# A change to a kernel

A Trainium2 kernel in raw Bass. Each change is traced through the code before it is run; then its result is given, and at the end why.

## The inputs

From the reference program:

~~~python
D_MODEL = 1024
BATCH = 1
SEQ = 512
DEPTH = 1
POOL_WIDTH = D_MODEL // 2
POOL_WINDOWS = (2, 4, 8, 16)
N_POOL_GROUPS = len(POOL_WINDOWS)
POOL_GROUP = POOL_WIDTH // N_POOL_GROUPS
HEAD_DIM = 64
N_HEADS = (D_MODEL // 2) // HEAD_DIM
N_KV = 2
HEADS_PER_KV = N_HEADS // N_KV
Q_WIDTH = N_HEADS * HEAD_DIM
KV_WIDTH = N_KV * HEAD_DIM
CMP_STRIDE = 16
CMP_BLOCK = 2 * CMP_STRIDE
CMP_HIDDEN = 4 * HEAD_DIM
SLC_BLOCK = 64
N_SELECT = 16
WINDOW = 512
Q_BLOCK = SLC_BLOCK
ALIBI_MAX = 8.0
MIX_SIZES = (POOL_WIDTH, Q_WIDTH, KV_WIDTH, KV_WIDTH, KV_WIDTH, KV_WIDTH, KV_WIDTH, KV_WIDTH, 3 * N_HEADS, 2 * D_MODEL)
MIX_IN = sum(MIX_SIZES)
V_SLOTS = (3, 5, 7)
D_FF = 2816
ALPHA = (2.0 * DEPTH) ** 0.25
BETA = (8.0 * DEPTH) ** -0.25
LN_EPS = 1e-5
NEG = -1e30
FORCE = 1e9
kernel_name = 'hybrid_pool_nsa_macaron_block'
~~~

The reference program's inputs, by name, type and shape:

~~~text
x: float32 [1, 512, 1024]
c: float32 [1, 1024]
ln_in_g: float32 [1024]
ln_in_b: float32 [1024]
w_ada: float32 [1, 1024, 9216]
b_ada: float32 [1, 9216]
ffn1_w_in: float32 [1, 1024, 5632]
ffn1_w_out: float32 [1, 2816, 1024]
ln1_g: float32 [1, 1024]
ln1_b: float32 [1, 1024]
w_mix_in: float32 [1, 1024, 3864]
pool_w: float32 [1, 4, 128, 128]
pool_scale: float32 [1, 512]
cmp_pos_k: float32 [1, 32, 64]
cmp_k_w1: float32 [1, 2048, 256]
cmp_k_w2: float32 [1, 256, 64]
cmp_pos_v: float32 [1, 32, 64]
cmp_v_w1: float32 [1, 2048, 256]
cmp_v_w2: float32 [1, 256, 64]
w_branch_a: float32 [1, 512, 1024]
w_branch_b: float32 [1, 512, 1024]
w_mix_out: float32 [1, 1024, 1024]
ln2_g: float32 [1, 1024]
ln2_b: float32 [1, 1024]
ffn2_w_in: float32 [1, 1024, 5632]
ffn2_w_out: float32 [1, 2816, 1024]
ln3_g: float32 [1, 1024]
ln3_b: float32 [1, 1024]
~~~

## The kernel

This version passes the check below. Parts that the changes do not touch are left out, as marked.

~~~python
import math
from contextlib import ExitStack
import numpy as np
import concourse.bass as bass
from concourse import mybir
F32 = mybir.dt.float32
F32R = mybir.dt.float32r
ALU = mybir.AluOpType
ACT = mybir.ActivationFunctionType
AX = mybir.AxisListType
P = 128
D = 1024
T = 512
KT = D // P
TT = T // P
F = 2816
FT = F // P
HEADS, HEAD = 8, 64
# ... lines 19 to 21 left out
N_CMP = T // STRIDE - 1
# ... lines 23 to 27 left out
NEG = -1e30
# ... lines 29 to 32 left out
IN_PANELS = 2 * FT
# ... lines 34 to 44 left out
C_BADA, C_LNG, C_LNB, C_PSCALE, C_C = 0, 72, 104, 136, 140
N_COLS = 148
LNS = 4
P_OFF = [0, 128, 384, 768]
P_LEN = 1280
PAIR_UNITS = [(j, br) for j in range(HPG) for br in range(2)]
NPU = len(PAIR_UNITS)
TURNS = [(0, (0, 1)), (1, (0, 1)), (2, (0,)), (2, (1,)), (3, (0,)), (3, (1,))]
TURN_BANK = [4, 5, 7]
PT_T = 3 * P
# ... lines 55 to 64 stand in the diff
O_X = SBUF_BASE
O_HHI = O_X + 4 * KT * T
O_HLO = O_HHI + 4 * KT * T
O_RAW = O_HLO + 4 * KT * T
O_WHI = O_RAW + 2 * 4096
O_WLO = O_WHI + 4 * 4096
O_ADARAW = O_WLO + 4 * 4096
O_ACC = O_ADARAW + 3 * 2048
O_SCR = O_ACC + 3 * 4096
O_REGION = O_SCR + 4 * 2048
O_CONST = O_REGION + 2 * FT * 4 * T
def need(eng, sem, value):
    if not isinstance(value, int) or value > 0:
        eng.wait_ge(sem, value)
def build(nc, xT, cols, ada_w, ada1, ffn_in, ffn_out, mix_w, pool_w, branch_w, mixout_w,
          w1, w2, pos, ident_in, dist_in, cbias_in, cmask_in, icnt_in, out):
    with ExitStack() as ctx:
        def at(name, shape, offset, dt=F32):
            return nc.alloc_sbuf_tensor_at(name, shape, dt, offset=offset)
        ctx.enter_context(nc.sbuf_tensor("whole", [P, 53200], F32))
        X = at("X", [P, KT, T], O_X)
        h_hi = at("h_hi", [P, KT, T], O_HHI, F32R)
# ... lines 87 to 89 left out
        w_lo = at("w_lo", [P, 4, 1024], O_WLO, F32R)
        ada_raw = at("ada_raw", [P, 3, 512], O_ADARAW)
        acc = at("acc", [P, 3, 1024], O_ACC)
        scr = at("scr", [P, 4, T], O_SCR)
        hbuf = at("hbuf", [P, KT, T], O_REGION + 20480)
        act_hi = at("act_hi", [P, FT, T], O_REGION, F32R)
        act_lo = at("act_lo", [P, FT, T], O_REGION + FT * 2048, F32R)
        ada_first = [at(f"ada_first{k}", [P, KT, 2 * P], O_REGION + (8192 * k if k < 2 else 20480 + 8192 * k))
# ... lines 98 to 104 stand in the diff
        qT = at("qT", [P, 4, T], R)
        kT = at("kT", [P, 2, T], R + 8192)
        V = at("V", [P, 2, TT, P], R + 12288)
        vT = at("vT", [P, 2, T], R + 16384)
        w1v = at("w1v", [P, PAIRS, 256], R)
        blocks = at("blocks", [P, 4, PAIRS // 2, 64], R + 20480)
        PT = at("PT", [P, 2, 2, PT_LEN], O_ADARAW)
        Pr = at("Pr", [P, 2, 2, P_LEN], R + 20480)
        pads = at("pads", [P, 4, 528], R + 30720)
        hidden = at("hidden", [P, 4, 64], R + 39168)
        cbias = at("cbias", [P, TT, HEADS, N_CMP], R + 40960)
        PcT = at("PcT", [P, GROUPS, T], R + 40960)
        dist = at("dist", [P, T], R + 45056)
        abias = [at("abias0", [P, 2, T], R + 47104), at("abias1", [P, 2, T], R + 16384)]
        Pc = at("Pc", [P, TT, HEADS, CPAD], R + 51200)
        cmask = at("cmask", [P, TT, CPAD], R + 55296)
        G = at("G", [P, TT, 24], R + 55808)
        nmax = at("nmax", [P, 64], R + 56192)
        psumv = at("psumv", [P, 64], R + 56448)
        pscl = at("pscl", [P, 64], R + 56704)
        cst = at("cst", [P, 3, 32], R + 56960)
        pool_hi = at("pool_hi", [P, 4, T], R + 57344, F32R)
        pool_lo = at("pool_lo", [P, 4, T], R + 65536, F32R)
        o_hi = at("o_hi", [P, 4, T], R + 73728, F32R)
        o_lo = at("o_lo", [P, 4, T], R + 81920, F32R)
        w1k = at("w1k", [P, PAIRS, 256], R + 73728)
        mixed_hi = at("mixed_hi", [P, KT, T], R, F32R)
        mixed_lo = at("mixed_lo", [P, KT, T], R + 16384, F32R)
        tab = at("tab", [P, 2, 2, T], R + 32768)
# ... lines 134 to 139 left out
        mod = at("mod", [P, 6, 8], o + 2432)
# ... lines 141 to 145 left out
        st = at("st", [P, 8, TT], o + 4352)
        colp = at("colp", [P, 24], o + 4480)
        assert o + 4576 <= 229344
        psum = ctx.enter_context(nc.psum_tensor("psum", [P, 8, T], F32))
        def bank(n, w=T):
            return psum[:, n, 0:w]
        def sem(name):
            return ctx.enter_context(nc.semaphore(name))
# ... lines 154 to 177 left out
        stats_small = sem("stats_small")
        rows_made = sem("rows_made")
        rows_ready = sem("rows_ready")
        rows_copied = sem("rows_copied")
# ... lines 182 to 188 left out
        first_cols = sem("first_cols")
        first_mod = sem("first_mod")
# ... lines 191 to 197 left out
        scaled = sem("scaled")
        xhat_done = sem("xhat_done")
        h_made = sem("h_made")
        h_hi_done = sem("h_hi_done")
# ... lines 202 to 206 left out
        hidden_made = sem("hidden_made")
# ... lines 208 to 254 left out
        N_ADA = {1: 6, "mix": 6, 2: 2}
        ADA_CHUNK = {1: 2, "mix": 5, 2: 8}
        ADA_SLOT = {1: [0, 0, 0], "mix": [16, 16, 16], 2: [32, 32, 32]}
        def ada_slot_count(phase, step, q):
            per = 2 if N_ADA[phase] == 6 else 1
# ... lines 260 to 265 left out
        def _(sp):
# ... lines 267 to 269 left out
            def ada_unit(phase, step, q):
                u = ADA_BASE[phase] + N_ADA[phase] * step + q
                need(sp, ada_used, u - (2 if N_ADA[phase] == 6 else 1))
                col = (ADA_CHUNK[phase] + q // 2) * 1024 + (q % 2) * 512
                sp.dma_start(ada_raw[:, q % 3, :], ada_w[step, :, col:col + 512]).then_inc(
                    ada_landed[q % 3], 16)
            def feed_forward(n):
                base = in_base(n)
                def step(it, with_ada, with_panels=True):
                    for j in range(4):
# ... lines 280 to 282 left out
                        if with_ada:
                            per = N_ADA[n]
# ... lines 285 to 304 left out
            for i in range(4):
                sp.dma_start(X[:, 2 * i:2 * i + 2, :], xT[:, 2 * i:2 * i + 2, :]).then_inc(
# ... lines 307 to 338 left out
            for i, m in enumerate(LAST_ORDER):
                sp.wait_ge(x_scaled, 8 * 3 + i + 1)
                sp.dma_start(out[m, :, :], X[:, m, :]).then_inc(out_stored, 16)
            sp.wait_ge(out_stored, 16 * KT)
        @block.gpsimd
        def _(gp):
            gp.memset(ones[:, :], 1.0).then_inc(memset_done, 1)
            gp.memset(cpad[:, :, :], 0.0).then_inc(memset_done, 1)
            def split(p, slot):
                gp.wait_ge(split_hi, p + 1)
                gp.tensor_tensor(w_lo[:, slot, :], raw[:, slot % 2, :], w_hi[:, slot, :].bitcast(F32),
                                 ALU.subtract).then_inc(split_done, 1)
# ... lines 351 to 378 left out
            for L, end in ((1, B_MIX), (2, B_FFN2)):
# ... lines 380 to 397 left out
                for m in range(KT):
                    gp.wait_ge(h_hi_done, 8 * L + m + 1)
                    gp.tensor_tensor(h_lo[:, m, :], hbuf[:, m, :], h_hi[:, m, :].bitcast(F32),
                                     ALU.subtract).then_inc(h_split, 1)
            splits(start, N_PANELS)
            gp.wait_ge(z_done, 8 * 3)
            for m in range(POOL_NORM, KT):
                gp.wait_ge(rows_copied, 2 * 1 + 1)
                gp.tensor_tensor(X[:, m, :], X[:, m, :], scr[:, 2, :], ALU.mult).then_inc(pool_scaled, 1)
                gp.wait_ge(rows_copied, 2 * 1 + 2)
                gp.wait_ge(pool_scaled, m - POOL_NORM + 1)
                gp.tensor_tensor(X[:, m, :], X[:, m, :], scr[:, 3, :], ALU.subtract).then_inc(xhat_pool, 1)
        @block.tensor
        def _(pe):
# ... lines 412 to 416 left out
            def panel_over_h(p, wslot, b, h_wait=None):
                pe.wait_ge(split_done, p + 1)
                for k in range(KT):
                    if h_wait is not None:
                        pe.wait_ge(h_split, h_wait + k + 1)
                    ins = product(bank(b), wslot, k, h_hi[:, k, :], h_lo[:, k, :], k == 0, k == KT - 1)
                ins.then_inc(panels_used, 1)
            def turn_modulation(s, b, taken):
                need(pe, ada_taken, taken)
                for m in range(8):
                    ins = pe.transpose(psum[:, b + m // 4, (m % 4) * P:(m % 4) * P + P],
# ... lines 428 to 449 stand in the diff
                for m in range(KT):
                    if m % 2 == 0:
                        pe.wait_ge(x_landed[m // 2], 16)
                    q = 32 * (m % 2)
                    pe.matmul(psum[q:q + 32, 0, :], ones[:, 0:32], X[:, m, :], start=(m < 2), stop=(m >= 6))
                    pe.wait_ge(x_squared if m % 2 else sq_done, m // 2 + 1)
# ... lines 456 to 461 stand in the diff
                    ins = pe.matmul(psum[:, 1, 2 * t:2 * t + 2], sqsum[:, t * P:(t + 1) * P], pick[:, :],
                                    start=True, stop=True)
                ins.then_inc(x_stats, 1)
# ... lines 465 to 471 stand in the diff
                for i, added in enumerate((s_added, q_added)):
                    pe.wait_ge(added, 7 * L)
                    for t in range(TT):
                        ins = pe.transpose(psum[:, 6 + i, t * P:(t + 1) * P],
                                           scr[:, i, t * P:(t + 1) * P], ident[:, :])
                    ins.then_inc(stats_ready, 1)
                for i in range(2):
                    pe.wait_ge(rows_made, 2 * L - 1 + i)
# ... lines 480 to 488 stand in the diff
                for i in range(FIRST * KT):
                    k, m = divmod(i, FIRST)
                    if m == 0:
                        if n == 1 and k + AHEAD < KT:
                            first_modulation_rows(k + AHEAD)
# ... lines 494 to 506 stand in the diff
                pe.wait_ge(ada_used, ADA_BASE[n] + 8 * N_ADA[n])
                zb = 0 if n == 1 else 16
                ada0 = 0 if n == 1 else 6
                def out_tiles(it):
                    for m4 in range(4):
                        m = 4 * it + m4
                        if it == 0 and m4 < N_ADA[n] // 2:
                            turn_modulation(m4, 6, ada0 + m4)
                        if not isinstance(it, int) or m >= 2:
                            pe.wait_ge(z_done, zb + m - 1)
                        k = 0
                        for j, kn in enumerate(OUT_SPLIT):
                            i = 3 * m4 + j
                            pe.wait_ge(split_done, ob + 12 * it + i + 1)
                            if it == 0 and m4 == 0:
                                pe.wait_ge(act_split, cb + k + kn)
                            for kk in range(kn):
                                ins = product(bank(4 + m4 % 2), i % 4, kk, act_hi[:, k, :],
                                              act_lo[:, k, :], k == 0, k == FT - 1)
                                k += 1
                            ins.then_inc(panels_used, 1)
                out_tiles(0)
                out_tiles(1)
                pe.wait_ge(ada_taken, ada0 + N_ADA[n] // 2)
                norm_stats(1 if n == 1 else 3)
# ... lines 532 to 543 stand in the diff
                n = MIX8.index(name)
                b = n % 2
                if n in (2, 3):
                    pe.wait_ge(kv_blocks, 4 * (n - 1))
                if n > 3:
                    pe.wait_ge(act_evac, n - 3)
                p = pidx[name]
                panel_over_h(p, p % 4, b, h_wait)
            k8_panel("kc", 8)
# ... lines 553 to 556 left out
            for kv in range(2):
                for i in range(PAIRS):
                    half = i // 8
                    ins = pe.matmul(psum[0:CROWS, 2, 256 * kv:256 * kv + 256],
# ... lines 561 to 565 left out
            for n in range(4):
                ins = pe.transpose(psum[:, 3, 64 * n:64 * n + CROWS], scr[0:CROWS, 0, P * n:P * n + P],
# ... lines 568 to 733 left out
            pe.wait_ge(ada_used, ADA_BASE["mix"] + 8 * N_ADA["mix"])
            for m in range(KT):
# ... lines 736 to 741 left out
                for k in range(KT):
                    if m == 0:
                        pe.wait_ge(br_split, k + 1)
                    ins = product(bank(m % 2), p % 4, k, mixed_hi[:, k, :], mixed_lo[:, k, :],
# ... lines 746 to 751 left out
        def _(act):
            chain = [0]
            def link(ins):
                chain[0] += 1
                ins.then_inc(act_chain, 1)
                act.wait_ge(act_chain, chain[0])
            def split(p, slot, filled):
                act.wait_ge(raw_landed[slot % 2], 16 * filled)
                need(act, panels_used, p - 3)
                act.activation(w_hi[:, slot, :], raw[:, slot % 2, :], ACT.Copy).then_inc(split_hi, 1)
            todo = [0]
            def split_before(used):
                while todo[0] < min(used + 3, N_PANELS):
                    p = todo[0]
                    split(p, p % 4, p // 2 + 1)
                    todo[0] += 1
            def wait_used(used):
                split_before(used)
                act.wait_ge(panels_used, used)
            def square(L, m):
                act.wait_ge(z_done, 8 * (L - 1) + m + 1)
                if m >= 2:
                    act.wait_ge(q_added, 7 * (L - 1) + max(m - 2, 1))
# ... lines 775 to 797 stand in the diff
                    def make_h(m):
                        act.wait_ge(xhat_done, 8 * L + m + 1)
                        if L == 0:
                            act.wait_ge(first_mod, m + 1)
# ... lines 802 to 812 stand in the diff
                                first_row(m + AHEAD)
                            for p in FIRST_SPLITS[m]:
                                split(p, p % 4, p // 2 + 1)
                                todo[0] += 1
                            if m + 1 < KT:
                                make_h(m + 1)
                                make_hi(m + 1)
                        else:
                            if m and m + 1 < KT:
                                make_h(m + 1)
                            make_hi(m)
                            if m == 0:
                                make_h(1)
                if L == 0:
                    act.wait_ge(mod_ready, 1)
                for m in range(KT) if L < 3 else LAST_ORDER:
                    if L == 3 and m >= POOL_NORM:
                        act.wait_ge(xhat_pool, m - POOL_NORM + 1)
                    else:
                        act.wait_ge(xhat_done, 8 * L + m + 1)
                    act.activation(X[:, m, :], X[:, m, :], ACT.Identity,
                                   bias=mod[:, 3, m:m + 1], scale=mod[:, 2, m:m + 1]).then_inc(x_scaled, 1)
            def feed_forward(n):
                base, cb = in_base(n), chunk_base(n)
                def chunk(it, c2, b=None):
                    c = 2 * it + c2
                    if not (isinstance(c, int) and c == 0):
                        act.wait_ge(hidden_made, cb + c)
                        act.activation(act_hi[:, c - 1, :] if isinstance(c, int) else
                                       act_hi[:, bass.ds(c - 1, 1), :].rearrange("p o t -> p (o t)"),
                                       scr[:, 1 - c2, :], ACT.Copy).then_inc(act_hi_done, 1)
                    if b is None:
                        split(base + 2 * c + 3, (2 * c2 + 3) % 4, base // 2 + c + 2)
                        act.wait_ge(panels_used, base + 2 * c + 1)
                    need(act, act_split, cb + c - 1)
                    act.activation(scr[:, c2, :], bank(2 * c2 if b is None else b), ACT.Tanh,
                                   scale=0.5).then_inc(tanh_done, 1)
                    if b is None:
                        split(base + 2 * c + 4, 2 * c2, base // 2 + c + 3)
# ... lines 852 to 866 left out
                act.wait_ge(hidden_made, cb + FT)
                act.activation(act_hi[:, FT - 1, :], scr[:, (FT - 1) % 2, :], ACT.Copy).then_inc(act_hi_done, 1)
# ... lines 869 to 874 left out
            act.activation(cact[:, :], colv[:, C_C:C_C + 8], ACT.Tanh, scale=0.5).then_inc(c_tanh, 1)
            for m in range(0, KT, 2):
                act.wait_ge(x_landed[m // 2], 16)
                act.activation(hbuf[:, m, :], X[:, m, :], ACT.Square).then_inc(sq_done, 1)
# ... lines 879 to 893 left out
            def taken(name):
# ... lines 895 to 897 left out
            for g in range(4):
                wait_used(taken(f"u{g}"))
# ... lines 900 to 903 left out
                act.activation(pads[:, g % 2, 16:528], bank(k8_bank(f"u{g}")), ACT.Copy).then_inc(act_evac, 1)
                if g >= 1:
                    act.wait_ge(pool_delta, g + 1)
                    act.activation(pool_hi[:, g - 1, :], pads[:, 2 + (g - 1) % 2, 16:528],
                                   ACT.Copy).then_inc(pool_hi_done, 1)
            act.wait_ge(pool_delta, 5)
            act.activation(pool_hi[:, 3, :], pads[:, 3, 16:528], ACT.Copy).then_inc(pool_hi_done, 1)
# ... lines 911 to 915 left out
            act.activation(sq, sq, ACT.Tanh, scale=GELU_A).then_inc(cmp_tanh, 1)
            wait_used(taken("gate"))
            act.activation(vT[:, 0, :], bank(k8_bank("gate")), ACT.Tanh, scale=0.5).then_inc(act_evac, 1)
            wait_used(taken("q0"))
            act.activation(qT[:, 0, :], bank(k8_bank("q0")), ACT.Copy, scale=HEAD ** -0.5).then_inc(act_evac, 1)
            for j in range(1, 4):
                wait_used(taken(f"q{j}"))
                act.activation(qT[:, j, :], bank(k8_bank(f"q{j}")), ACT.Copy, scale=HEAD ** -0.5).then_inc(act_evac, 1)
            act.wait_ge(cmp_shifted, 1)
            act.activation(Pc[:, :, :, 0:N_CMP], Pc[:, :, :, 0:N_CMP], ACT.Exp).then_inc(cmp_exp, 1)
            for br, name in enumerate(("kslc", "kwin")):
                wait_used(taken(name))
                act.activation(kT[:, br, :], bank(k8_bank(name)), ACT.Copy).then_inc(act_evac, 1)
# ... lines 929 to 935 left out
            def take_turned(u, i):
# ... lines 937 to 943 left out
                act.activation(dst, src, ACT.Copy).then_inc(turned_act, 1)
            def take_heads(j):
                act.wait_ge(o_made, 2 * j + 2)
                act.activation(o_hi[:, j, :], bank(O_BANK), ACT.Copy).then_inc(o_hi_done, 1)
            for t in range(TT):
                exps(0, t)
            for v, name in enumerate(("vslc", "vwin")):
                wait_used(taken(name))
                act.activation(vT[:, v, :], bank(k8_bank(name)), ACT.Copy).then_inc(act_evac, 1)
            for g in range(4):
                act.wait_ge(pool_mixed, g + 1) if g < 3 else act.wait_ge(panels_used, taken("poolw"))
                act.activation(pool_hi[:, g, :], bank(4 + g), ACT.Copy,
                               scale=colv[:, C_PSCALE + g:C_PSCALE + g + 1]).then_inc(poolout_hi, 1)
# ... lines 957 to 971 left out
            for m in range(KT):
                b = 4 * (m % 2)
                for q in range(2):
# ... lines 975 to 977 left out
                    act.activation(tab[:, m % 2, q, :], bank(b + q), ACT.Tanh, scale=0.5).then_inc(br_tanh, 1)
# ... lines 979 to 981 left out
                act.activation(mixed_hi[:, m, :], tab[:, m % 2, 0, :], ACT.Copy).then_inc(br_hi, 1)
# ... lines 983 to 994 left out
        def _(dve):
            chain = [0]
            def link(ins):
                chain[0] += 1
                ins.then_inc(dve_chain, 1)
                dve.wait_ge(dve_chain, chain[0])
            def sums(L, m):
# ... lines 1002 to 1007 left out
                dve.tensor_tensor(scr[:, 0, :], a, X[:, m, :], ALU.add).then_inc(s_added, 1)
            def squares(L, m):
# ... lines 1010 to 1014 left out
                a = scr[:, 2, :] if m == 1 else scr[:, 1, :]
                dve.tensor_tensor(scr[:, 1, :], a, scr[:, 2 + m % 2, :], ALU.add).then_inc(q_added, 1)
            def modulation(b, chunk):
                for i in range(2):
                    ins = dve.tensor_reduce(colp[:, 4 * i:4 * i + 4],
                                            bank(b + i).rearrange("p (m c) -> p m c", c=P), AX.X, ALU.add)
                link(ins)
                dve.tensor_tensor(ada[:, 8 * chunk:8 * chunk + 8], colp[:, 0:8],
                                  colv[:, C_BADA + 8 * chunk:C_BADA + 8 * chunk + 8],
                                  ALU.add).then_inc(ada_taken, 1)
            def norm_columns(L):
                g = colv[:, C_LNG + 8 * L:C_LNG + 8 * L + 8]
                b = colv[:, C_LNB + 8 * L:C_LNB + 8 * L + 8]
                if L < 3:
                    sh = ada[:, 24 * L:24 * L + 8]
                    sc = ada[:, 24 * L + 8:24 * L + 16]
                    link(dve.tensor_scalar(mod[:, 5, :], sc, 1.0, None, ALU.add))
                    dve.tensor_tensor(mod[:, 0, :], mod[:, 5, :], g, ALU.mult)
                    link(dve.tensor_tensor(mod[:, 1, :], mod[:, 5, :], b, ALU.mult))
                    dve.tensor_scalar(mod[:, 2, :], g, ALPHA, None, ALU.mult)
                    dve.tensor_scalar(mod[:, 3, :], b, ALPHA, None, ALU.mult)
                    dve.tensor_tensor(mod[:, 1, :], mod[:, 1, :], sh, ALU.add).then_inc(mod_ready, 1)
                else:
                    dve.tensor_scalar(mod[:, 2, :], g, 1.0, None, ALU.mult)
                    dve.tensor_scalar(mod[:, 3, :], b, 1.0, None, ALU.mult).then_inc(mod_ready, 1)
# ... lines 1040 to 1047 stand in the diff
                    for i in range(2):
                        dve.wait_ge(stats_ready, 2 * L - 1 + i)
                        ins = dve.tensor_reduce(st[:, 6 * i, :], bank(6 + i).rearrange("p (t c) -> p t c", c=P),
                                                AX.X, ALU.add)
                        if i == 0:
                            link(ins)
                            ins = dve.tensor_scalar(st[:, 0, :], st[:, 0, :], 1.0 / D, None, ALU.mult)
                        link(ins)
                    link(dve.tensor_tensor(st[:, 2, :], st[:, 0, :], st[:, 0, :], ALU.mult))
                    link(dve.scalar_tensor_tensor(st[:, 3, :], st[:, 6, :], 1.0 / D, st[:, 2, :], ALU.mult, ALU.subtract))
                dve.tensor_scalar(st[:, 3, :], st[:, 3, :], 0.0, EPS, ALU.max, ALU.add).then_inc(var_done, 1)
                dve.wait_ge(std_done, L + 1)
                link(dve.reciprocal(st[:, 5, :], st[:, 4, :]))
                link(dve.tensor_tensor(st[:, 6, :], st[:, 5, :], st[:, 5, :], ALU.mult))
# ... lines 1062 to 1070 stand in the diff
                                      ident[:, :].rearrange("p (o c) -> p o c", o=1).broadcast_to([P, TT, P]),
                                      st[:, row, :].rearrange("p (t o) -> p t o", o=1).broadcast_to([P, TT, P]),
                                      ALU.mult).then_inc(rows_made, 1)
            def normalize_tile(L, m):
                if m < (POOL_NORM if L == 3 else KT):
                    if L in (1, 2):
                        dve.wait_ge(rows_ready, 2 * L + 1)
                    else:
                        dve.wait_ge(rows_copied, 2 * (L // 3) + 1)
                    dve.tensor_tensor(X[:, m, :], X[:, m, :], bank(6) if L in (1, 2) else scr[:, 2, :],
                                      ALU.mult).then_inc(scaled, 1)
                if m >= 1:
                    if L in (1, 2):
                        dve.wait_ge(rows_ready, 2 * L + 2)
                    else:
                        dve.wait_ge(rows_copied, 2 * (L // 3) + 2)
                    dve.wait_ge(scaled, 8 * L + m)
                    dve.tensor_tensor(X[:, m - 1, :], X[:, m - 1, :], bank(7) if L in (1, 2) else scr[:, 3, :],
                                      ALU.subtract).then_inc(xhat_done, 1)
# ... lines 1090 to 1092 left out
            def ada_unit(phase, step, q):
                u = ADA_BASE[phase] + N_ADA[phase] * step + q
                dve.wait_ge(ada_landed[q % 3], 16 * ada_slot_count(phase, step, q))
                a = acc[:, q // 2, (q % 2) * 512:(q % 2) * 512 + 512]
                if isinstance(step, int):
                    sc = cact[:, step:step + 1]
                else:
                    sc = cact[:, bass.ds(step, 1)]
                if isinstance(step, int) and step == 0:
                    dve.tensor_scalar(a, ada_raw[:, q % 3, :], sc, None, ALU.mult).then_inc(ada_used, 1)
                else:
                    dve.wait_ge(ada_used, u - N_ADA[phase] + 1)
                    dve.scalar_tensor_tensor(a, ada_raw[:, q % 3, :], sc, a, ALU.mult, ALU.add).then_inc(ada_used, 1)
            def feed_forward(n):
                base, cb = in_base(n), chunk_base(n)
                def lo(c, b):
                    dve.wait_ge(act_hi_done, cb + c + 1)
                    if isinstance(c, int):
                        hi, lo_ = act_hi[:, c, :], act_lo[:, c, :]
                    else:
                        hi = act_hi[:, bass.ds(c, 1), :].rearrange("p o t -> p (o t)")
                        lo_ = act_lo[:, bass.ds(c, 1), :].rearrange("p o t -> p (o t)")
                    dve.tensor_tensor(lo_, scr[:, b, :], hi.bitcast(F32), ALU.subtract).then_inc(act_split, 1)
                def chunk(it, c2, with_ada, b=None):
                    c = 2 * it + c2
                    if not (isinstance(c, int) and c == 0):
                        lo(c - 1, 1 - c2)
                    dve.wait_ge(tanh_done, cb + c + 1)
# ... lines 1121 to 1133 stand in the diff
                    chunk(c // 2, c % 2, c >= 2, 2 * c)
                with dve.Fori(2, KT) as it:
                    chunk(it, 0, True)
                    chunk(it, 1, True)
                with dve.Fori(KT, FT // 2) as it:
                    chunk(it, 0, False)
                    chunk(it, 1, False)
                lo(FT - 1, (FT - 1) % 2)
            def residual(L, gate_chunk, factor, used):
# ... lines 1143 to 1145 left out
                for m in range(KT):
# ... lines 1147 to 1151 left out
                    if m == 0:
                        dve.wait_ge(ada_taken, cols0 + 1)
                        link(dve.tensor_scalar(mod[:, 4, :], ada[:, 8 * gate_chunk:8 * gate_chunk + 8], factor,
# ... lines 1155 to 1161 left out
                    dve.scalar_tensor_tensor(X[:, m, :], bank(y_bank + m % 2), mod[:, 4, m:m + 1], X[:, m, :],
                                             ALU.mult, ALU.add).then_inc(z_done, 1)
# ... lines 1164 to 1170 left out
            link(dve.scalar_tensor_tensor(cact[:, :], cact[:, :], 1.0, colv[:, C_C:C_C + 8], ALU.add, ALU.mult))
            link(dve.tensor_scalar(cact[:, :], cact[:, :], 0.5, None, ALU.mult))
            dve.wait_ge(memset_done, 2)
            dve.tensor_copy(cpad[:, :, 0:1], cact[:, :].rearrange("p (r o) -> p r o", o=1)).then_inc(cpad_made, 1)
            g0, b0 = colv[:, C_LNG:C_LNG + 8], colv[:, C_LNB:C_LNB + 8]
            link(dve.tensor_scalar(first_b[:, :], colv[:, C_BADA + 8:C_BADA + 16], 1.0, None, ALU.add))
            dve.tensor_scalar(mod[:, 2, :], g0, ALPHA, None, ALU.mult)
            dve.tensor_scalar(mod[:, 3, :], b0, ALPHA, None, ALU.mult).then_inc(mod_ready, 1)
            for m in range(1, KT, 2):
                dve.wait_ge(x_landed[m // 2], 16)
                dve.tensor_tensor(hbuf[:, m, :], X[:, m, :], X[:, m, :], ALU.mult).then_inc(x_squared, 1)
            dve.wait_ge(x_summed, 1)
# ... lines 1183 to 1189 stand in the diff
                                         ALU.add, ALU.mult)
                dve.scalar_tensor_tensor(mod[:, 1, k:k + 1], shift_, colv[:, C_BADA + k:C_BADA + k + 1],
                                         mod[:, 5, k:k + 1], ALU.add, ALU.add).then_inc(first_mod, 1)
            def first_low(k):
                dve.wait_ge(h_hi_done, k + 1)
# ... lines 1195 to 1217 stand in the diff
            norm(1)
            norm_tiles(1)
            def taken(name):
                return B_MIX + MIX.index(name) + 1
            dve.wait_ge(h_split, 16)
            for i in range(4):
                ins = dve.memset(pads[:, i, 0:16], 0.0)
            ins.then_inc(pool_delta, 1)
            dve.memset(Pc[:, :, :, N_CMP:CPAD], 0.0)
            for kv, name in enumerate(("kc", "vc")):
                dve.wait_ge(panels_used, taken(name))
                for half in range(2):
                    for r in range(2):
                        for g in range(GROUPS):
                            src = psum[64 * g:64 * g + 64, kv, r:T:2].rearrange("p (n i) -> p i n", i=8)
                            dst = blocks[64 * r:64 * r + 64, 2 * kv + half, :, 32 * g:32 * g + 32]
                            pp = posv[64 * r:64 * r + 64, kv:kv + 1, 8 * half:8 * half + 8]\
                                .rearrange("p o i -> p i o").broadcast_to([64, 8, 32])
                            ins = dve.tensor_tensor(dst, src, pp, ALU.add)
                            if r == 1:
                                ins.then_inc(kv_blocks, 1)
            for g, w in enumerate(WINDOWS):
# ... lines 1240 to 1244 left out
                link(dve.tensor_tensor(s[:, 1:528], u[:, 1:528], u[:, 0:527], ALU.add))
                step = 2
                cur, oth = s, scr[:, 2:4, :].rearrange("p a t -> p (a t)")
# ... lines 1248 to 1256 left out
                dve.tensor_tensor(s[:, 16:32], head, u[:, 16:32], ALU.subtract).then_inc(pool_delta, 1)
                if g >= 1:
                    dve.wait_ge(pool_hi_done, g)
                    dve.tensor_tensor(pool_lo[:, g - 1, :], pads[:, 2 + (g - 1) % 2, 16:528],
                                      pool_hi[:, g - 1, :].bitcast(F32), ALU.subtract).then_inc(pool_split, 1)
            dve.wait_ge(pool_hi_done, 4)
            dve.tensor_tensor(pool_lo[:, 3, :], pads[:, 3, 16:528],
                              pool_hi[:, 3, :].bitcast(F32), ALU.subtract).then_inc(pool_split, 1)
# ... lines 1265 to 1271 left out
            dve.scalar_tensor_tensor(scr[0:CROWS, 0, :], sq, 1.0, hb, ALU.add, ALU.mult).then_inc(cmp_act, 1)
# ... lines 1273 to 1285 left out
            dve.tensor_scalar(G[:, :, :], gt, 0.5, 0.5, ALU.mult, ALU.add).then_inc(gates_taken, 1)
# ... lines 1287 to 1352 left out
            def take_heads(j):
                dve.wait_ge(o_hi_done, j + 1)
                dve.tensor_tensor(o_lo[:, j, :], bank(O_BANK), o_hi[:, j, :].bitcast(F32),
                                  ALU.subtract).then_inc(o_split, 1)
# ... lines 1357 to 1360 left out
            for v in range(2):
                dve.wait_ge(v_turned, v + 1)
                dve.tensor_copy(V[:, v, :, :].rearrange("p t c -> p (t c)"), bank(2 + v)).then_inc(v_taken, 1)
            for g in range(4):
                dve.wait_ge(poolout_hi, g + 1)
                dve.scalar_tensor_tensor(pool_lo[:, g, :], bank(4 + g), colv[:, C_PSCALE + g:C_PSCALE + g + 1],
                                         pool_hi[:, g, :].bitcast(F32), ALU.mult, ALU.subtract).then_inc(poolout_split, 1)
            for g in range(GROUPS):
                dve.wait_ge(cmp_PT, g + 1)
                dve.tensor_copy(PcT[:, g, :], bank(4 + g)).then_inc(cmp_PT_taken, 1)
# ... lines 1371 to 1389 left out
            def mixed_lo_part(m):
                dve.wait_ge(br_hi, m + 1)
                dve.tensor_tensor(mixed_lo[:, m, :], tab[:, m % 2, 0, :], mixed_hi[:, m, :].bitcast(F32),
                                  ALU.subtract).then_inc(br_split, 1)
            for m in range(KT):
# ... lines 1395 to 1398 left out
                for q in range(2):
                    dve.wait_ge(br_tanh, 2 * m + q + 1)
                    dve.scalar_tensor_tensor(tab[:, m % 2, q, :], tab[:, m % 2, q, :], 1.0, bank(b + 2 + q),
                                             ALU.add, ALU.mult).then_inc(br_gated, 1)
                dve.wait_ge(br_gated, 2 * m + 2)
                dve.tensor_tensor(tab[:, m % 2, 0, :], tab[:, m % 2, 0, :], tab[:, m % 2, 1, :],
                                  ALU.add).then_inc(br_mixed, 1)
# ... lines 1406 to 1417 left out
def _constants():
# ... lines 1419 to 1425 left out
    cb = np.where(d[:, None, :] < 0, NEG, -slopes[None, :, None] * d[:, None, :]).astype(np.float32)
    cb = cb.reshape(TT, P, HEADS, N_CMP).transpose(1, 0, 2, 3)
# ... lines 1428 to 1436 left out
    at = {f"u{g}": np.arange(P) + P * g for g in range(4)}
# ... lines 1438 to 1440 left out
        at[n] = np.arange(P) + kv0 + P * i
# ... lines 1442 to 1480 left out
    ins = {}
    for name in arrays:
        arrays[name] = np.ascontiguousarray(arrays[name])
        ins[name] = nc.dram_tensor(f"in_{name}", arrays[name].shape, F32, kind="ExternalInput").ap()
# ... lines 1485 to 1490 left out
~~~

## The check

Each version is built for the chip and then run in the instruction-level simulator with its race detector on. The run must end, and the outputs must be finite and agree with the reference within bounds. A version can fail by a data race, a semaphore race, a deadlock, NaN or inf, wrong values, a read of memory that it has not written, or a refusal by the build. The simulator fills memory that was never written with NaN and refuses most reads of bytes that still belong to an earlier tile. The race detector takes semaphore waits and drains, with what follows from them, as order. Queue order serves between TensorE's matmuls and transposes, except in the row-tile case below; on another engine it does not order a compute instruction's write after an earlier compute instruction's read, whatever the distance. It also counts as data races, when nothing orders them, two engines on one PSUM bank and 32-partition quadrant, reads included; two matmuls from different row tiles of one tiling mode into one bank and quadrant; and two Pool instructions in which different Q7 cores both read or both write the same 16 partitions, the cores being counted from each operand's start partition. A wait on an engine's compute instruction covers its earlier compute instructions. Most reads of SBUF or PSUM bytes last written under another tensor's name are refused, padding included.

## Change 1, to the kernel above

~~~diff
--- before.py
+++ after.py
@@ -55,10 +55,11 @@
 PT_LEN = 13 * P
 O_BANK = 6
 FIRST = 6
-FIRST_LOADS = [("a", 0), ("p", 0), ("a", 1), ("p", 1), ("a", 2), ("p", 2), ("a", 3), ("a", 4), ("p", 3), ("a", 5),
-               ("a", 6), ("a", 7), ("p", 4), ("p", 5), ("p", 6)]
+FIRST_LOADS = [("p", 0), ("a", 0), ("a", 1), ("a", 2), ("a", 3), ("p", 1), ("a", 4), ("a", 5), ("p", 2), ("a", 6),
+               ("a", 7), ("p", 3), ("p", 4), ("p", 5), ("p", 6)]
 FIRST_SPLITS = [[2], [3], [4], [5], [], [6], [], []]
-AHEAD = 2
+AHEAD = 4
+FIRST_BANK = [6, 7, 4, 5, 6, 7, 6, 7]
 POOL_NORM = 5
 LAST_ORDER = [0, 1, 5, 2, 3, 6, 4, 7]
 SBUF_BASE = 16512
@@ -98,7 +99,7 @@
                      for k in range(KT)]
         R = O_REGION
         cpad = at("cpad", [P, KT, 32], R + 86016)
-        arow = at("arow", [P, 2, 2 * P], R + 87040)
+        arow = at("arow", [P, KT, 2 * P], O_ACC)
         sqsum = at("sqsum", [P, T], R + 16384)
         pick = at("pick", [P, 2], R + 89088)
         first_b = at("first_b", [P, 8], R + 89600)
@@ -428,22 +429,22 @@
                                        acc[:, s, m * P:(m + 1) * P], ident[:, :])
                 ins.then_inc(ada_cols, 1)
             def first_modulation_rows(k):
-                b = 6 + k % 2
+                b = FIRST_BANK[k]
                 pe.wait_ge(ada0_landed[k], 16)
                 if k == 0:
                     pe.wait_ge(cpad_made, 1)
-                if k >= 2:
-                    pe.wait_ge(first_mod, k - 1)
+                if k >= AHEAD:
+                    pe.wait_ge(first_mod, k - AHEAD + 1 if k < 6 else k - 1)
                 for r in range(KT):
                     q = r % 4
                     ins = pe.matmul(psum[32 * q:32 * q + 32, b, 0:2 * P], cpad[:, r, :],
                                     ada_first[k][:, r, :], start=(r < 4), stop=(r >= 4))
                 ins.then_inc(first_rows, 1)
             def first_modulation_cols(k):
-                b = 6 + k % 2
+                b = FIRST_BANK[k]
                 pe.wait_ge(first_rows_taken, k + 1)
                 for i in range(2):
-                    ins = pe.matmul(psum[:, b, 2 * P + 2 * i:2 * P + 2 * i + 2], arow[:, k % 2, P * i:P * i + P],
+                    ins = pe.matmul(psum[:, b, 2 * P + 2 * i:2 * P + 2 * i + 2], arow[:, k, P * i:P * i + P],
                                     ones[:, 0:2], start=True, stop=True)
                 ins.then_inc(first_cols, 1)
             def first_norm():
@@ -456,6 +457,7 @@
                     ins = pe.matmul(psum[64 + q:96 + q, 0, :], ones[:, 0:32], hbuf[:, m, :],
                                     start=(m < 2), stop=(m >= 6))
                 ins.then_inc(x_summed, 1)
+            def first_norm_columns():
                 pe.wait_ge(pick_made, 5)
                 pe.wait_ge(x_sums_taken, 1)
                 for t in range(TT):
@@ -465,7 +467,7 @@
             def first_norm_row(i):
                 pe.wait_ge(stats_small, i + 1)
                 for t in range(TT):
-                    ins = pe.matmul(psum[:, 2 + i, t * P:(t + 1) * P], st[:, (5, 7)[i], t:t + 1].broadcast_to([P, P]),
+                    ins = pe.matmul(psum[:, 2 + i, t * P:(t + 1) * P], st[:, (0, 5)[i], t:t + 1].broadcast_to([P, P]),
                                     ident[:, :], start=True, stop=True)
                 ins.then_inc(rows_ready, 1)
             def norm_stats(L):
@@ -480,9 +482,9 @@
                     pe.matmul(bank(6 + i), ones[:, :], scr[:, i, :], start=True, stop=True).then_inc(rows_ready, 1)
             def feed_forward(n):
                 base, cb = in_base(n), chunk_base(n)
-                def chunk(it, c2, b):
+                def chunk(it, c2, b, taken=None):
                     c = 2 * it + c2
-                    need(pe, hidden_made, cb + c - 1 if b == 2 * c2 else 0)
+                    need(pe, hidden_made, cb + c - 1 if taken is None else taken)
                     for gu in range(2):
                         panel_over_h(base + 2 * c + gu, 2 * c2 + gu, b + gu)
                 h0 = 0 if n == 1 else 16
@@ -494,13 +496,19 @@
                         pe.wait_ge(h_split, h0 + k + 1)
                     if m == 3 and n == 1 and k + AHEAD < KT:
                         first_modulation_cols(k + AHEAD)
+                    if n == 1 and i == 2:
+                        pe.wait_ge(rows_copied, 2)
+                    if n == 1 and i in (4, 5):
+                        pe.wait_ge(first_mod, i - 1)
                     if i % 8 == 0:
                         pe.wait_ge(split_done, base + i // 8 + 1)
                     ins = product(bank(m), (i // 8) % 4, i % 8, h_hi[:, k, :], h_lo[:, k, :], k == 0, k == KT - 1)
                     if i % 8 == 7:
                         ins.then_inc(panels_used, 1)
-                chunk(1, 1, 6)
-                with pe.Fori(2, FT // 2) as it:
+                chunk(1, 1, 6, 0)
+                chunk(2, 0, 0, cb + 1)
+                chunk(2, 1, 2, cb + 2)
+                with pe.Fori(3, FT // 2) as it:
                     chunk(it, 0, 0)
                     chunk(it, 1, 2)
                 ob = base + IN_PANELS
@@ -532,12 +540,16 @@
             pe.wait_ge(memset_done, 1)
             first_norm()
             first_modulation_rows(0)
+            first_norm_columns()
+            first_modulation_rows(1)
             pe.wait_ge(const_landed, 16 * 4)
             first_norm_row(0)
+            first_norm_row(1)
             first_modulation_cols(0)
-            first_norm_row(1)
-            first_modulation_rows(1)
             first_modulation_cols(1)
+            for k in range(2, AHEAD):
+                first_modulation_rows(k)
+                first_modulation_cols(k)
             feed_forward(1)
             pidx = {name: B_MIX + i for i, name in enumerate(MIX)}
             def k8_panel(name, h_wait=None):
@@ -775,23 +787,19 @@
                 act.activation(scr[:, 2 + m % 2, :], X[:, m, :], ACT.Square).then_inc(sq_done, 1)
             def first_row(k):
                 act.wait_ge(first_rows, k + 1)
-                if k >= 2:
-                    act.wait_ge(first_cols, k - 1)
-                act.activation(arow[:, k % 2, :], psum[:, 6 + k % 2, 0:2 * P],
+                act.activation(arow[:, k, :], psum[:, FIRST_BANK[k], 0:2 * P],
                                ACT.Copy).then_inc(first_rows_taken, 1)
             def norm(L):
+                if L == 0:
+                    first_row(0)
                 act.wait_ge(var_done, L + 1)
                 act.activation(st[:, 4, :], st[:, 3, :], ACT.Sqrt).then_inc(std_done, 1)
                 if L == 0:
-                    first_row(0)
-                    split(1, 1, 1)
-                    todo[0] = 2
+                    first_row(1)
                 if L in (0, 3):
                     for i in range(2):
                         act.wait_ge(rows_ready, 2 * L + i + 1)
                         act.activation(scr[:, 2 + i, :], bank((6 if L else 2) + i), ACT.Copy).then_inc(rows_copied, 1)
-                if L == 0:
-                    first_row(1)
                 if L:
                     act.wait_ge(mod_ready, L + 1)
                 if L < 3:
@@ -802,11 +810,19 @@
                         act.activation(hbuf[:, m, :], X[:, m, :], ACT.Identity,
                                        bias=mod[:, 1, m:m + 1], scale=mod[:, 0, m:m + 1]).then_inc(h_made, 1)
                     def make_hi(m):
-                        act.wait_ge(h_made, 8 * L + m + 1)
+                        act.wait_ge(h_made, 8 * L + m)
                         act.activation(h_hi[:, m, :], hbuf[:, m, :], ACT.Copy).then_inc(h_hi_done, 1)
-                    make_h(0)
                     if L == 0:
-                        make_hi(0)
+                        act.wait_ge(xhat_done, 1)
+                        act.wait_ge(first_mod, 1)
+                        act.activation(h_hi[:, 0, :], X[:, 0, :], ACT.Identity,
+                                       bias=mod[:, 1, 0:1], scale=mod[:, 0, 0:1]).then_inc(h_hi_done, 1)
+                        split(1, 1, 1)
+                        todo[0] = 2
+                        for k in range(2, AHEAD):
+                            first_row(k)
+                    else:
+                        make_h(0)
                     for m in range(KT):
                         if L == 0:
                             if m + AHEAD < KT:
@@ -1040,8 +1056,9 @@
             def norm(L):
                 if L == 0:
                     dve.wait_ge(x_stats, 1)
-                    link(dve.tensor_copy(st[:, 0:2, :].rearrange("p i t -> p t i"),
-                                         psum[:, 1, 0:2 * TT].rearrange("p (t i) -> p t i", i=2)))
+                    dve.tensor_copy(st[:, 0:2, :].rearrange("p i t -> p t i"),
+                                    psum[:, 1, 0:2 * TT].rearrange("p (t i) -> p t i", i=2)).then_inc(stats_small, 1)
+                    dve.wait_ge(stats_small, 1)
                     link(dve.tensor_tensor(st[:, 2, :], st[:, 0, :], st[:, 0, :], ALU.mult))
                     link(dve.tensor_tensor(st[:, 3, :], st[:, 1, :], st[:, 2, :], ALU.subtract))
                 else:
@@ -1062,9 +1079,11 @@
                 link(dve.tensor_tensor(st[:, 6, :], st[:, 6, :], st[:, 3, :], ALU.mult))
                 link(dve.tensor_scalar(st[:, 6, :], st[:, 6, :], -0.5, 1.5, ALU.mult, ALU.add))
                 dve.tensor_tensor(st[:, 5, :], st[:, 5, :], st[:, 6, :], ALU.mult).then_inc(stats_small, 1)
+                if L == 0:
+                    return
                 dve.wait_ge(stats_small, 2 * L + 1)
                 dve.tensor_tensor(st[:, 7, :], st[:, 0, :], st[:, 5, :], ALU.mult).then_inc(stats_small, 1)
-                for i, row in enumerate((5, 7)) if L else ():
+                for i, row in enumerate((5, 7)):
                     if i:
                         dve.wait_ge(stats_small, 2 * L + 2)
                     dve.tensor_tensor(scr[:, i, :].rearrange("p (t c) -> p t c", c=P),
@@ -1121,13 +1140,17 @@
                     b0 = 2 * c2 if b is None else b
                     dve.scalar_tensor_tensor(scr[:, c2, :], scr[:, c2, :], 1.0, bank(b0),
                                              ALU.add, ALU.mult).then_inc(gated, 1)
-                    if with_ada:
-                        per = N_ADA[n] // 2
-                        for q in range(per * c2, per * c2 + per):
+                    per = N_ADA[n] // 2
+                    units = range(per * c2, per * c2 + per) if with_ada else ()
+                    if b is None:
+                        for q in units:
                             ada_unit(n, it, q)
                     dve.wait_ge(gated, cb + c + 1)
                     dve.wait_ge(panels_used, base + (FIRST if b is not None and b < FIRST else 2 * c + 2))
                     dve.tensor_tensor(scr[:, c2, :], scr[:, c2, :], bank(b0 + 1), ALU.mult).then_inc(hidden_made, 1)
+                    if b is not None:
+                        for q in units:
+                            ada_unit(n, it, q)
                 for q in range(N_ADA[n]):
                     ada_unit(n, 0, q)
                 for c in range(4):
@@ -1183,7 +1206,7 @@
             dve.tensor_copy(sqsum[:, :], bank(0)).then_inc(x_sums_taken, 1)
             def first_columns(k):
                 dve.wait_ge(first_cols, k + 1)
-                shift_, scale_ = psum[:, 6 + k % 2, 2 * P:2 * P + 1], psum[:, 6 + k % 2, 2 * P + 2:2 * P + 3]
+                shift_, scale_ = psum[:, FIRST_BANK[k], 2 * P:2 * P + 1], psum[:, FIRST_BANK[k], 2 * P + 2:2 * P + 3]
                 link(dve.scalar_tensor_tensor(mod[:, 5, k:k + 1], scale_, first_b[:, k:k + 1], b0[:, k:k + 1],
                                               ALU.add, ALU.mult))
                 dve.scalar_tensor_tensor(mod[:, 0, k:k + 1], scale_, first_b[:, k:k + 1], g0[:, k:k + 1],
@@ -1195,23 +1218,34 @@
                 dve.tensor_tensor(h_lo[:, k, :], hbuf[:, k, :], h_hi[:, k, :].bitcast(F32),
                                   ALU.subtract).then_inc(h_split, 1)
             def first_tile(m):
-                dve.wait_ge(rows_copied, 1)
-                dve.tensor_tensor(X[:, m, :], X[:, m, :], scr[:, 2, :], ALU.mult).then_inc(scaled, 1)
-                dve.wait_ge(rows_copied, 2)
+                if m == 0:
+                    dve.wait_ge(rows_ready, 1)
+                else:
+                    dve.wait_ge(rows_copied, 2)
+                dve.tensor_tensor(X[:, m, :], X[:, m, :], scr[:, 2, :] if m else bank(2),
+                                  ALU.subtract).then_inc(scaled, 1)
+                if m == 0:
+                    dve.wait_ge(rows_ready, 2)
                 dve.wait_ge(scaled, m + 1)
-                dve.tensor_tensor(X[:, m, :], X[:, m, :], scr[:, 3, :], ALU.subtract).then_inc(xhat_done, 1)
+                dve.tensor_tensor(X[:, m, :], X[:, m, :], scr[:, 3, :] if m else bank(3),
+                                  ALU.mult).then_inc(xhat_done, 1)
             norm(0)
+            first_tile(0)
             first_columns(0)
-            first_tile(0)
+            dve.wait_ge(xhat_done, 1)
+            dve.wait_ge(first_mod, 1)
+            link(dve.tensor_scalar(hbuf[:, 0, :], X[:, 0, :], mod[:, 0, 0:1], mod[:, 1, 0:1], ALU.mult, ALU.add))
+            first_low(0)
             first_columns(1)
+            first_columns(2)
             first_tile(1)
-            first_low(0)
+            first_columns(3)
             for m in range(1, KT):
                 if m + 1 < KT:
                     first_tile(m + 1)
                 first_low(m)
-                if m + 1 < KT:
-                    first_columns(m + 1)
+                if m - 1 + AHEAD < KT:
+                    first_columns(m - 1 + AHEAD)
             feed_forward(1)
             ob1 = B_FFN1 + IN_PANELS
             residual(1, 2, 0.25, lambda m: ob1 + 3 * m + 3)
~~~

### Trace

1. Hunks in order.
 - `FIRST_LOADS`, `AHEAD` 2→4, new `FIRST_BANK`: load order, lookahead, PSUM banks 4 to 7.
 - `arow` becomes `[P, KT, 256]` at `O_ACC` (8192 bytes, inside the 12288 of `acc`).
 - PE `first_modulation_rows/cols`: banks from `FIRST_BANK`, new `first_mod` waits.
 - `first_norm` is split; `first_norm_row` takes st rows (0, 5) instead of (5, 7).
 - PE `chunk` gets `taken`; waits are added at i = 2, 4, 5; chunks (2,0) and (2,1) are peeled.
 - PE main: new order of rows, columns and norm rows.
 - ACT `first_row`, `norm`: `h_made` target lowered by one, `h_hi[0]` made straight from X.
 - DVE `norm(0)`: `stats_small` moved to the copy, early return.
 - DVE `chunk`: ada units after `hidden_made` for the first four.
 - DVE `first_columns`, `first_tile`, main order: tile 0 reads banks 2 and 3 directly; hbuf[0] is made on DVE.

2. Modulation banks. `FIRST_BANK = [6,7,4,5,6,7,6,7]`. Rows 0 to 3 use four fresh banks. k=4 waits `first_mod` 1, and bank 6 was last read by `first_columns(0)`. k=5 waits 2 (bank 7, k=1). k=6 waits k-1 = 5 (k=4), and k=7 waits 6 (k=5). Each count is exactly the last reader's. In the FFN, i=4 (bank 4) waits `first_mod` 3 and i=5 waits 4, which are columns 2 and 3. Closed.

3. Does `arow` in `O_ACC` collide with `acc`? `acc` is first written by DVE `ada_unit(n, 0, q)` in `feed_forward(1)`. DVE has by then passed `dve.wait_ge(first_cols, 8)` in `first_columns(7)`, so PE has read all `arow` slots, and PE's reads follow ACT's writes through `first_rows_taken`. Step 0 writes all six 512-column pieces of `acc` before step 1 reads any. Each k has its own slot, so the removed `first_cols` wait is not needed. Closed.

4. Statistics. The copy increments `stats_small` to 1 and st[5] raises it to 2, so the L=0 total stays 2 and norm(1)'s targets 3 and 4 still match. PE row 0 waits 1 and reads st[0], the mean; row 1 waits 2 and reads st[5]. `first_tile` subtracts the first row and multiplies by the second: (x − mean)·rstd. The algebra holds.

5. `h_made` count. L=0 now makes seven (m = 1 to 7), and `make_hi(m)` waits m: 1 for m=1, 7 for m=7. At L=1, `make_h(0)` raises 7 to 8, and `make_hi(0)` waits 8·1+0 = 8. At L=2 the target is 16 and the count reaches 16. Consistent among the printed uses.
 For h[0], ACT writes `h_hi[:, 0]` from X with `mod`, while DVE writes `hbuf[:, 0]`, links, and `first_low(0)` waits `h_hi_done` 1. A rounding difference goes into `h_lo`. DVE's write over the old squares in hbuf[0] comes after `x_summed`.
 ACT later rescales X[0] in place: its own read is covered by the wait on `h_made` ≥ 1, and DVE's read by `xhat_done` ≥ 8. Closed.

6. Deadlock in the pipeline? PE issues rows and columns 0 to 3; cols(2) needs ACT `first_row(2)`, which follows h_hi[0], and that needs `first_mod` 1 and `xhat_done` 1, both from DVE work on cols(0) and norm rows already issued.
 - Trip k=0: rows(4) needs `first_mod` 1; i=0 needs `h_split` 1; cols(4) at i=3 needs `first_row(4)`, in ACT's m=0.
 - Middle trip k=2: rows(6) at i=12 needs `first_mod` 5, which DVE m=1 gives after cols(4). ACT m=2 then takes row 6, and its split(4) needs `panels_used` 1 (i=7).
 - Last: rows(7) at i=18 needs 6 (DVE m=2), and cols(7) at i=21 needs `first_row(7)` in ACT m=3. Split(5) there needs `panels_used` 2 (i=15), whose cols(6) needs only row 6.
 No cycle. The SP waits around `FIRST_LOADS` are left out, so nothing is claimed of them.

7. FFN chunks. `chunk(1, 1, 6, 0)` writes banks 6 and 7; their readers columns 6 and 7 precede `first_low(7)`, covered by `h_split` 8. c=4 writes banks 0 and 1 after `hidden_made` 1 (c=0); c=5 writes 2 and 3 after 2 (c=1). c=6 in the loop waits `cb + c - 1` = 5, which covers c=4. DVE's postponed ada units keep their order and `ada_used` counts. Closed.

8. Banks 2 and 3 in the first norm. PE writes bank 2 and increments `rows_ready` to 1, then bank 3 to 2. ACT in `norm(0)`:
 `act.wait_ge(rows_ready, 2 * L + i + 1)` then `act.activation(scr[:, 2 + i, :], bank((6 if L else 2) + i), ACT.Copy)`.
 At i=0 this waits 1 and reads bank 2, all 128 partitions.
 DVE in `first_tile(0)`: `dve.wait_ge(rows_ready, 1)` then `dve.tensor_tensor(X[:, m, :], X[:, m, :], scr[:, 2, :] if m else bank(2), ALU.subtract)`. It also reads bank 2 on all quadrants.
 Does anything order the two reads? ACT's preceding waits are `first_rows` 1, `var_done` 1, `first_rows` 2 and `rows_ready` 1. None comes from DVE's tile 0 read; `var_done` is an earlier DVE instruction. DVE's preceding waits are `std_done` 1, from ACT's Sqrt, and `rows_ready` 1; neither follows ACT's copy. `rows_copied` is waited only for m ≥ 1, and ACT does not wait `scaled`. Both engines are released by the same increment.

9. The same for bank 3: ACT waits `rows_ready` 2, DVE waits `rows_ready` 2 and `scaled` 1, with no edge between them. PE's wait `rows_copied` 2 at i=2 and `h_split` 1 protect the banks from PE's next write, but do not separate ACT from DVE. In the old `first_tile`, DVE read only `scr` after `rows_copied`, so this pair of readers is new.

10. Does a pair of reads matter? The Trainium skill's page "PSUM — Partial Sum Buffer" says ScalarE-read with VectorE-read on one bank and quadrant raises the collision error, and colliding readers mostly get wrong data. The check also counts such reads as a race. The code elsewhere sequences such pairs, as `take_heads` does through `o_hi_done`.

11. Ranking. Counts, bank reuse, aliasing and the printed pipeline close. What remains is the unordered ACT and DVE reads of bank 2, then of bank 3, at the very start of the kernel, absent of any ordering edge on every schedule. The forecast is that the race detector reports a PSUM bank conflict between ACT's row copy and DVE's `first_tile(0)`.

Verdict before the run: it fails with a data race (chance of passing: 4 in 100).

### Result

The version failed with a data race.

~~~text
PsumBankConflict: PSUM bank conflict (core 0): Activation READ(psum) and the earlier DVE READ(psum) both use PSUM bank 2, partitions 0-31, and nothing orders them: the earlier instruction is DVE instruction #26 and engine Activation is only synchronized with DVE instructions through #20.
Prior Instruction I-6328 : DVE TensorTensor wait:S[rows_ready]>=1 out=[dt.float32@X_49_set:[[4096, 128], [1, 512]]] in=[dt.float32@X_49_set:[[4096, 128], [1, 512]], dt.float32@psum_set+1024:[[4096, 128], [1, 512]]] op=AluOpType.subtract  update:S[scaled]++1
Current Instruction I-5195 : ACT Activation wait:S[rows_ready]>=1 out=[dt.float32@scr_57_set+1024:[[2048, 128], [1, 512]]] in=[dt.float32@psum_set+1024:[[4096, 128], [1, 512]], 0, 1, 0] func=ActivationFunctionType.Copy  update:S[rows_copied]++1
~~~

## Trying a fix

Step 8 found this fault, step 9 its bank 3 twin. I-6328 is DVE's subtract, #26; I-5195 is ACT's row copy, likely ordered only through `var_done` at #20. ACT must copy after `scaled` 1, then `xhat_done` 1, keeping DVE's direct reads.

~~~diff
--- before.py
+++ after.py
@@ -800,4 +800,6 @@
                     for i in range(2):
                         act.wait_ge(rows_ready, 2 * L + i + 1)
+                        if L == 0:
+                            act.wait_ge((scaled, xhat_done)[i], 1)
                         act.activation(scr[:, 2 + i, :], bank((6 if L else 2) + i), ACT.Copy).then_inc(rows_copied, 1)
                 if L:
~~~

DVE's tile 0 needs only PE's two rows and ACT's earlier Sqrt, so the new waits close no cycle. The next `scaled` and `xhat_done` increments come from tile 1, which waits `rows_copied` 2, hence after both ACT waits. PE's reuse of the banks still follows the copies, and no count changes. The remaining risk is a second fault behind this early one, for instance around the left-out SP waits for `FIRST_LOADS`. Chance of passing: 83 in 100.

The patched version passed the check.

The run confirms that the two added waits on ACT close both unordered pairs in the simulator without a deadlock; the patched version was not run on a chip. The patch cures the fault and keeps DVE's direct reads. It gives up the overlap of ACT's row copies with DVE's tile 0 reads of the same banks. The "likely" before `var_done` can go, by a count back over printed lines: #26 is tile 0's subtract, #25 the last multiply into `st[:, 5, :]`, #24 to #21 the four linked instructions before it, back to the reciprocal, and #20 the `tensor_scalar` that raises `var_done`. The run shows no further place to mend.

## Why change 1 failed

The rule, in the check's terms and in the Trainium skill's page "PSUM — Partial Sum Buffer", is that two engines that access one bank and quadrant at the same time collide, reads included; the check reports such a pair when nothing orders it. Before the change, ACT was the sole reader of banks 2 and 3 in the first norm, and DVE used `scr` after `rows_copied`. On a chip the two reads can overlap; whether they do depends on when each engine arrives.

The trace in hindsight. The forecast was right. Step 8 decided it by listing the waits of both engines around the bank 2 reads, step 9 found the second pair, and step 10 supplied the rule for reads; these hold. Recounted: `h_made` ends L = 0 at 7, L = 1 at 15 and reaches 16 at `make_h(0)` of L = 2, as step 5 needs; `stats_small` is 2 after L = 0; the `first_mod` targets for k = 4 to 7 are 1, 2, 5, 6. The patched version keeps the bank, `arow` and pipeline changes and passes, so the simulator found no fault in what steps 2 to 7 argue. Step 6 left the SP waits open because those lines are left out; the pass settles that doubt for the simulator only.

To carry over. When a change lets one engine read a PSUM bank directly while another engine's copy out of the same 32-partition quadrant of that bank remains, check that the semaphore waits, with what follows from them, order the two reads; a shared wait on the TensorE producer orders neither against the other.
